# A change to a kernel

A Trainium2 kernel in Tile. Each change is traced through the code before it is run; then its result is given, and at the end why.

## The inputs

From the reference program:

~~~python
D_MODEL = 1024
BATCH = 1
SEQ = 1024
DEPTH = 1
DEC_BATCH = 8
DEC_SEQ = 1
PAST_LEN = 1024
PAGE_SIZE = 128
MLA_HEADS = 8
Q_LORA = 384
KV_LORA = 256
NOPE_DIM = 64
ROPE_DIM = 32
V_DIM = 64
ROPE_THETA = 10000.0
Q_BLOCK = 128
M_HEADS = 4
M_DIM = 128
CHUNK = 128
MLA_WIDTH = MLA_HEADS * V_DIM
MLSTM_WIDTH = M_HEADS * M_DIM
MIX_WIDTH = MLA_WIDTH + MLSTM_WIDTH
D_FF = 2816
PLE_DIM = 256
EPS = 1e-6
OFF_KV = Q_LORA
OFF_KR = OFF_KV + KV_LORA
OFF_MQ = OFF_KR + ROPE_DIM
OFF_MK = OFF_MQ + MLSTM_WIDTH
OFF_MV = OFF_MK + MLSTM_WIDTH
OFF_MO = OFF_MV + MLSTM_WIDTH
OFF_MI = OFF_MO + MLSTM_WIDTH
OFF_MF = OFF_MI + M_HEADS
IN_COLS = OFF_MF + M_HEADS
kernel_name = "hymba_mla_mlstm_macaron_step"
_first_inputs = setup_inputs
_narrow_inputs = setup_inputs
~~~

The reference program's inputs, by name, type and shape:

~~~text
x_prompt: float32 [1, 1024, 1024]
x_sample: float32 [8, 1, 1024]
p_prompt: float32 [1, 1, 1024, 256]
p_sample: float32 [1, 8, 1, 256]
cache_ckv: float32 [1, 80, 128, 256]
cache_krope: float32 [1, 80, 128, 32]
state_C: float32 [1, 8, 4, 128, 128]
state_n: float32 [1, 8, 4, 128]
state_m: float32 [1, 8, 4]
page_table: int32 [8, 8]
g_ff1: float32 [1, 1024]
w_ff1_gate: float32 [1, 1024, 2816]
w_ff1_up: float32 [1, 1024, 2816]
w_ff1_down: float32 [1, 2816, 1024]
g_mix: float32 [1, 1024]
w_in: float32 [1, 1024, 2728]
g_q: float32 [1, 384]
w_uq: float32 [1, 384, 768]
g_kv: float32 [1, 256]
w_uk: float32 [1, 256, 512]
w_uv: float32 [1, 256, 512]
b_gate_i: float32 [1, 4]
b_gate_f: float32 [1, 4]
g_attn_out: float32 [1, 512]
g_mlstm_out: float32 [1, 4, 128]
w_out: float32 [1, 1024, 1024]
g_ff2: float32 [1, 1024]
w_ff2_gate: float32 [1, 1024, 2816]
w_ff2_up: float32 [1, 1024, 2816]
w_ff2_down: float32 [1, 2816, 1024]
g_ple: float32 [1, 1024]
w_ple_gate: float32 [1, 1024, 1024]
w_ple_proj: float32 [1, 256, 1024]
g_final: float32 [1024]
~~~

## The kernel

This version passes the check below. Parts that the changes do not touch are left out, as marked.

~~~python
import heapq
from contextlib import ExitStack
import concourse.bass as bass
from concourse import mybir
from concourse._compat import with_exitstack
F32 = mybir.dt.float32
F32R = mybir.dt.float32r
I32 = mybir.dt.int32
AF = mybir.ActivationFunctionType
ALU = mybir.AluOpType
AX = mybir.AxisListType
PSUM = bass.MemoryType.PSUM
D = 1024
S = 1024
NB_S = 8
T = S + NB_S
G = 3
N = T // G
GS = [slice(g * N, (g + 1) * N) for g in range(G)]
# ... lines 20 to 26 stand in the diff
NC = S // CH
N_PAGES = 8
PAGE = 128
KV = 256
QL = 384
EPS = 1e-6
NEG = -1.0e30
RSQ = AF.Abs_reciprocal_sqrt
POOL_ADDS = 5
POOL_LO = 5
NBIG = 43
# ... lines 38 to 45 stand in the diff
LOOK = 3
LAT_FIN = 12.0
EARLY = 3
LIFT_POOL = (0, 2, 4)
WARM = 14
ACT_NORM = (1, 3, 5)
SKEW = 3
# ... lines 53 to 56 left out
MID2 = (0, 1)
# ... lines 58 to 64 left out
LAT_W = 12.0
# ... lines 66 to 72 left out
ML_GAP = 1
ML_E = 3.5
ML_E3 = 3.6
MIX_X = (2, 2)
MIX_M0 = (1, 4)
MIX_N0 = (0, 0)
# ... lines 79 to 85 stand in the diff
G_FF1, G_MIX, G_FF2, G_PLE, G_FIN, G_Q, G_KV, G_AT, G_ML = 0, 8, 16, 24, 32, 40, 43, 45, 49
class Emitter:
    def __init__(self):
        self.t = 0.0
        self.q = []
        self.n = 0
        self.gens = []
    def later(self, us, fn):
        heapq.heappush(self.q, (self.t + us, self.n, fn))
        self.n += 1
    def add(self, gen, every, delay=0.0):
        self.gens.append([gen, every, self.t + delay])
    def spend(self, us):
        self.t += us
        while self.q and self.q[0][0] <= self.t:
            heapq.heappop(self.q)[2]()
        for g in list(self.gens):
            while g[2] <= self.t:
                g[2] += g[1]
                if next(g[0], self) is self:
                    self.gens.remove(g)
                    break
    def finish(self, gen):
        for g in list(self.gens):
            if g[0] is gen:
                self.gens.remove(g)
        for _ in gen:
            pass
    def flush(self):
        while self.q:
            heapq.heappop(self.q)[2]()
@with_exitstack
def trunk(ctx: ExitStack, tc, I, O):
    nc = tc.nc
    pe, act, dve, pool, sp = nc.tensor, nc.scalar, nc.vector, nc.gpsimd, nc.sync
    em = Emitter()
# ... lines 122 to 132 left out
    def B(shape, dt=F32, p="b"):
        t = big.tile(shape, dt, tag="b", name=nm(p))
        return t
    def SC(n=N, dt=F32, rows=128, p="s"):
        t = scr.tile([rows, n], dt, tag="s", name=nm(p))
        return t
# ... lines 139 to 144 left out
    def PS(shape, p="ps"):
        t = psp.tile(shape, F32, tag="ps", name=nm(p))
        return t
# ... lines 148 to 152 left out
    def split(hi, lo, src, eng=None):
        act.copy(hi, src)
        if eng is pool:
            pool.tensor_tensor(out=lo, in0=src, in1=hi.bitcast(F32), op=ALU.subtract)
        else:
            dve.tensor_tensor(out=lo, in0=src, in1=hi.bitcast(F32), op=ALU.subtract)
    def loadw(ap, n, parts=1):
        raw = B([128, n * 128], F32, "wr")
        hi = B([128, n, 128], F32R, "wh")
        lo = B([128, n, 128], F32R, "wl")
        r3 = raw.rearrange("p (k f) -> p k f", k=n)
        m = n // parts
        for j in range(parts):
            sp.dma_start(out=raw[:, j * m * 128:(j + 1) * m * 128], in_=ap[:, j * m * 128:(j + 1) * m * 128])
            split(hi[:, j * m:(j + 1) * m, :], lo[:, j * m:(j + 1) * m, :], r3[:, j * m:(j + 1) * m, :])
        return hi, lo
    def mm3(ps, whi, wlo, xhi, xlo, first, last):
        pe.matmul(ps, whi, xhi, start=first, stop=False)
        pe.matmul(ps, whi, xlo, start=False, stop=False)
        pe.matmul(ps, wlo, xhi, start=False, stop=last)
    def mmk(ps, w, x, c):
        wh, wl = w
        n = len(x)
        for k in range(n):
            mm3(ps, wh[:, k, :], wl[:, k, :], x[k][0][:, c], x[k][1][:, c], k == 0, k == n - 1)
    class Acts:
        def __init__(self, p):
            self.p = p
            self.g = [None] * G
            self.last = None
        def alloc(self, g):
            if self.last is None:
                self.last = B([128, G, N], F32R, self.p)
            self.g[g] = [B([128, 3, N], F32R, self.p) for _ in range(5)]
        def at(self, k, lo, g):
            i = 2 * k + lo
            if i == 15:
                return self.last[:, g, :]
            return self.g[g][i // 3][:, i % 3, :]
        def outs(self, g, k0=0, n=KD):
            return [(self.at(k, 0, g), self.at(k, 1, g)) for k in range(k0, k0 + n)]
    def mmg(ps, w, x, g):
        wh, wl = w
        for k in range(KD):
            mm3(ps, wh[:, k, :], wl[:, k, :], x.at(k, 0, g), x.at(k, 1, g), k == 0, k == KD - 1)
    def newton(r, v, t):
        dve.scalar_tensor_tensor(out=t, in0=r, scalar=-0.5, in1=r, op0=ALU.mult, op1=ALU.mult)
        dve.tensor_tensor(out=t, in0=t, in1=v, op=ALU.mult)
        dve.scalar_tensor_tensor(out=r, in0=t, scalar=1.5, in1=r, op0=ALU.add, op1=ALU.mult)
    def rsqrt(v, n):
        r, t = TN([128, n], p="r"), TN([128, n], p="t")
# ... lines 204 to 216 stand in the diff
                pool.tensor_tensor(out=acc[0], in0=acc[0], in1=q, op=ALU.add)
            else:
                dve.tensor_tensor(out=acc[1], in0=acc[1], in1=q, op=ALU.add)
        if acc[1] is not None:
            dve.tensor_tensor(out=acc[0], in0=acc[0], in1=acc[1], op=ALU.add)
        return acc[0]
    def norm_r(acc, d, n, r=None):
        ps = PS([128, 512], "ns")[:, 0:n]
        pe.matmul(ps, ones, acc, start=True, stop=True)
        if r is None:
            r = SC(n, p="r")
        v, t = SC(n, p="v"), SC(n, p="t")
        act.activation(r, ps, RSQ, bias=epsc, scale=1.0 / d)
        dve.tensor_scalar(out=v, in0=ps, scalar1=1.0 / d, scalar2=EPS, op0=ALU.mult, op1=ALU.add)
        newton(r, v, t)
        return r
    def norm_b(acc, srcs, outs, g0, c, full=None):
        r = norm_r(acc, 128 * len(srcs), c.stop - c.start)
        for k, s in enumerate(srcs):
            if full is None:
                x = SC(N, p="xf")
            else:
                x = full[k][:, c]
            dve.scalar_tensor_tensor(out=x, in0=s[:, c], scalar=gc[:, g0 + k:g0 + k + 1], in1=r, op0=ALU.mult, op1=ALU.mult)
            if outs is not None:
                split(outs[k][0], outs[k][1], x, pool if k < POOL_LO else None)
    class Norm:
        def __init__(self, h, p, g0):
# ... lines 245 to 258 stand in the diff
            self.x.alloc(g)
            norm_b(self.acc.pop(g), self.h, self.x.outs(g), self.g0, GS[g])
    def pair(p):
        return (B([128, T], F32R, p + "h"), B([128, T], F32R, p + "l"))
    def units(n, early):
        out = []
        for g in range(G):
            out += [(i, g) for i in range(early)]
# ... lines 267 to 412 stand in the diff
    b32 = C([32, 2], name="b32")
    b4 = C([MH, 2], name="b4")
    def consts():
        for t, n in ((ident, "ident"), (mask_qk, "mask_qk"), (mask_st, "mask_st"), (dmask, "dmask"), (b32, "b32"), (b4, "b4")):
            sp.dma_start(out=t, in_=I[n])
# ... lines 418 to 429 stand in the diff
    def spill_h():
        for k in range(KD):
            sp.dma_start(out=hsp[k * 128:(k + 1) * 128, :], in_=h[k])
    zs = {}
    sq = C([128, 4, MH, NB_S], name="sq")
    heads = {}
    def head_evac(hd, i):
        def f(ps, c):
            if hd not in heads:
                heads[hd] = {}
            if i not in heads[hd]:
                heads[hd][i] = B([128, S], F32, "qkvo"[i] + "m")
            dst = heads[hd][i]
            n = min(c.stop, S) - c.start
            parts = [(dst[:, c.start:c.start + n], ps[:, 0:n])]
            if c.stop > S:
                parts.append((sq[:, i, hd, :], ps[:, n:n + NB_S]))
            for d, s in parts:
                if i == 1:
                    act.activation(d, s, AF.Copy, scale=KSCALE)
                elif i == 3:
                    act.activation(d, s, AF.Sigmoid)
                else:
                    dve.tensor_copy(d, s)
        return f
    def win_unit(i, g):
        for j in range(i, min(i + AHEAD_IN, 22)):
            if j not in win_w:
                load_in(j)
        ps = PS([128, N], "pz")
        mmg(ps, win_w[i], u, g)
        c = GS[g]
# ... lines 462 to 493 left out
    def gates():
# ... lines 495 to 497 left out
        for i in range(2):
            rows = slice(64 + 32 * i, 64 + 32 * i + MH)
# ... lines 500 to 549 left out
        gs = TN([MH, 2, NB_S], p="gs")
# ... lines 551 to 571 left out
        sp.dma_start(out=trig, in_=I["trig"])
# ... lines 573 to 583 left out
    def mlstm(hd):
        q, k, v, o = (heads[hd][i] for i in range(4))
        nmb = B([128, NC, CH], F32, "nmb")
        sp.dma_start(out=nmb, in_=md2[hd].partition_broadcast(128))
# ... lines 588 to 602 left out
        st = {}
# ... lines 604 to 647 left out
        for _ in range(1 + ML_GAP):
# ... lines 649 to 660 left out
        def store():
            sp.dma_start(out=O["C_p"][hd], in_=caug[:, 0:CH])
            sp.dma_start(out=O["n_p"][:, hd:hd + 1], in_=caug[:, CH:CH + 1])
            sp.dma_start(out=xd[hd], in_=x)
# ... lines 665 to 686 left out
        sp.dma_start(out=ct, in_=I["state_C"][:, :, hd, :].rearrange("b d e -> d b e"))
# ... lines 688 to 694 left out
        sp.dma_start(out=vsd[hd], in_=vs)
        vb = B([128, NB_S, 128], F32, "vb")
        sp.dma_start(out=vb, in_=vsd[hd].partition_broadcast(128))
# ... lines 698 to 712 left out
        sp.dma_start(out=O["C_s"][:, hd].rearrange("b d e -> d b e"), in_=ct)
        yield
    def mlstm_sample_out():
        sp.dma_start(out=O["n_s"], in_=nst)
# ... lines 717 to 719 left out
        pd = PS([128, n], "pd1")
        pe.matmul(pd, ones, qn, start=True, stop=True)
# ... lines 722 to 731 left out
        pe.matmul(pd2, ones, qn, start=True, stop=True)
# ... lines 733 to 735 left out
    us = units(22, EARLY)
# ... lines 737 to 770 left out
    sp.dma_start(out=cos4, in_=I["trig4"][0])
    sp.dma_start(out=sin4, in_=I["trig4"][1])
# ... lines 773 to 781 left out
    def load_q(i):
        raw = B([128, 2, 3 * 128], F32, "uq")
        sp.dma_start(out=raw, in_=I["w_uq"][2 * i:2 * i + 2].rearrange("m p f -> p m f"))
        hi, lo = (B([128, 2, 3, 128], F32R, "uqh") for _ in range(2))
# ... lines 786 to 788 left out
        def f():
            sp.dma_start(out=dst[rows, :], in_=qp[:, 0:S])
        em.later(6.0, f)
    def q_rope(r, w):
        qp = B([128, T], F32, "qr")
        for g in range(G):
            c = GS[g]
            p1, p2 = PS([128, N]), PS([128, N])
            mmk(p1, w[0], cq, c)
            mmk(p2, w[1], cq, c)
            qf, t2 = qp[:, c], SC(p="t2")
# ... lines 800 to 809 left out
        sp.dma_start(out=ukT, in_=I["w_ukT"][:, 2 * p:2 * p + 2, :])
# ... lines 811 to 832 left out
    def load_uk():
        wr = B([128, 4, 2 * 128], F32, "uk")
        sp.dma_start(out=wr, in_=I["w_uk"].rearrange("m p f -> p m f"))
        hi, lo = (B([128, 4, 2, 128], F32R, "ukh") for _ in range(2))
        split(hi, lo, wr.rearrange("p m (k f) -> p m k f", k=2))
        return hi, lo
    def load_uv():
        uvr = B([128, 2, 512], F32, "uvr")
        sp.dma_start(out=uvr, in_=I["w_uv"])
        hi, lo = (B([128, 2, 512], F32R, "uvh") for _ in range(2))
        split(hi, lo, uvr)
        return hi, lo
    def k_pair(p, w):
        for hf in range(2):
# ... lines 847 to 849 left out
            if hf == 0:
                kk = B([128, S], F32, "kk")
# ... lines 852 to 870 left out
        sp.dma_start(out=qp[0:64, :], in_=qnd[64 * hd:64 * hd + 64, :])
        sp.dma_start(out=kp[0:64, :], in_=kd[64 * hd:64 * hd + 64, :])
        sp.dma_start(out=qp[64:96, :], in_=qrd[32 * hd:32 * hd + 32, :])
# ... lines 874 to 913 left out
    def sample_attention():
        nk = C([96, 3, NB_S], name="nk")
        sp.dma_start(out=nk[:, 0, :], in_=cks[0:96, 0, :])
        sp.dma_start(out=nk[0:32, 1, :], in_=cks[96:128, 0, :])
        sp.dma_start(out=nk[32:96, 1, :], in_=cks[0:64, 1, :])
        sp.dma_start(out=nk[0:64, 2, :], in_=cks[64:128, 1, :])
# ... lines 920 to 926 left out
        sp.dma_start(out=uvr, in_=I["w_uv"])
# ... lines 928 to 944 left out
        nxt = load_t(0, 0)
        yield
        for bt in range(2):
            P = B([128, S], F32, "sP")
            for pp in range(4):
                kts = nxt
                nxt = load_t(bt, pp + 1) if pp < 3 else None
# ... lines 952 to 984 left out
            for i in range(2):
                ps = PS([128, 4, 128], "sT")
                for j in range(4):
                    pg = 4 * i + j
# ... lines 989 to 993 left out
            for pg in range(8):
# ... lines 995 to 997 left out
                elif pg == 6 and bt == 0:
                    nxt = load_t(1, 0)
# ... lines 1000 to 1063 left out
    def att_pv(hd, P, Q):
# ... lines 1065 to 1068 left out
        def tr(kb):
            j0 = max(0, kb - 4 * Q)
            ps = PS([128, 4, 128], "pT")
# ... lines 1072 to 1076 left out
            live = (slice(0, 4), slice(1, 4), slice(1, 4, 2), slice(1, 2))[j0]
            if kb % 2 == 0:
                dve.tensor_copy(px[:, live, :], ps[:, live, :])
            else:
                act.copy(px[:, live, :], ps[:, live, :])
            pxs[kb] = px
        for kb in range(SKEW):
            tr(kb)
            yield
        for kb in range(nkb):
            if kb + SKEW < nkb:
                tr(kb + SKEW)
            yield
            j0 = max(0, kb - 4 * Q)
            px = pxs.pop(kb)
            v = vtok[kb][:, 64 * hd:64 * hd + 64]
            for i, p0 in enumerate(PV_LIVE[j0]):
                if p0 < 2:
                    pe.matmul(po[64 * i:64 * i + 64, p0 * 128:256], v, px[:, 2 * i + p0:2 * i + 2, :].rearrange("p j q -> p (j q)"),
                              start=kb == 0, stop=kb == nkb - 1 - i)
            px = None
        r0 = 64 * (hd % 2)
        t = aT[hd // 2][r0:r0 + 64, 512 * Q:512 * Q + 512].rearrange("p (j q) -> p j q", j=4)
        act.copy(t[:, 0:4:3, :], po[0:64].rearrange("p (j q) -> p j q", j=2))
# ... lines 1101 to 1133 stand in the diff
        for hd in range(MH):
            x = B([128, NC, CH], F32, "xr")
            sp.dma_start(out=x, in_=xd[hd])
            xm.append(x)
    def mix_m(g):
        c0, c1 = g * N // CH, min((g + 1) * N - 1, S - 1) // CH + 1
        o = g * N - c0 * CH
        n = min((g + 1) * N, S) - g * N
        for hd in range(MH):
            gcol = gc[:, G_ML + hd:G_ML + hd + 1]
            ps = PS([128, 512], "hT")
            for c in range(c0, c1):
                pe.transpose(ps[:, (c - c0) * CH:(c - c0 + 1) * CH], xm[hd][:, c, :], ident)
            parts = [(ps[:, o:o + n], 0, n)]
            if g == G - 1:
                parts.append((xs[:, hd * NB_S:(hd + 1) * NB_S], n, N))
            for src, a, b in parts:
                hh, hl = mixin.at(4 + hd, 0, g)[:, a:b], mixin.at(4 + hd, 1, g)[:, a:b]
# ... lines 1152 to 1158 stand in the diff
        wo[m] = loadw(I["w_out"][m], KD)
        h.append(B([128, T], F32, "h2"))
        sp.dma_start(out=h[m], in_=hsp[m * 128:(m + 1) * 128, :])
    def out_unit(m, g):
        for j in range(m, min(m + AHEAD, KD)):
            if j not in wo:
                load_o(j)
        if g == 0:
            wh, wl = wo[m]
            pm, pa = PS([128, N], "wom"), PS([128, N], "woa")
            for ps, k0 in ((pm, 4), (pa, 0)):
                for k in range(k0, k0 + 4):
                    mm3(ps, wh[:, k, :], wl[:, k, :], mixin.at(k, 0, g), mixin.at(k, 1, g), k == k0, k == k0 + 3)
            t = SC(p="wt")
            dve.tensor_tensor(out=t, in0=pa, in1=accs[0], op=ALU.mult)
            dve.tensor_tensor(out=h[m][:, GS[g]], in0=pm, in1=h[m][:, GS[g]], op=ALU.add)
            (pool if m in WO_POOL else dve).tensor_tensor(out=h[m][:, GS[g]], in0=h[m][:, GS[g]], in1=t, op=ALU.add)
        else:
            ps = PS([128, N], "wo")
            mmg(ps, wo[m], mixin, g)
            dve.tensor_tensor(out=h[m][:, GS[g]], in0=ps, in1=h[m][:, GS[g]], op=ALU.add)
        if g == G - 1:
            wo[m] = None
        em.spend(3.5)
    items = [(hd, Q) for hd in range(HEADS) for Q in range(2)]
    Ps = {}
    def scores():
        for n, (hd, Q) in enumerate(items):
# ... lines 1187 to 1205 left out
    for _ in vs:
# ... lines 1207 to 1210 left out
    def at(left, i):
        if (left, i) == MIX_X:
            mix_x()
        if (left, i) == MIX_M0:
            mixin.alloc(0)
            mix_m(0)
        if (left, i) == MIX_N0:
            load_o(0)
            load_o(1)
            for k, (hi, lo) in enumerate(mixin.outs(0, 0, 4)):
                x = SC(p="xf")
                dve.tensor_scalar(out=x, in0=aT[k][:, GS[0]], scalar1=gc[:, G_AT + k:G_AT + k + 1], scalar2=None, op0=ALU.mult)
                split(hi, lo, x, pool if k < 2 else None)
            accs.append(norm_a(aT, GS[0]))
        if (left, i) == MIX_B0:
            accs[0] = norm_r(accs[0], 512, N)
        if (left, i) == MIX_M1:
            mixin.alloc(1)
            mix_m(1)
        if (left, i) in OUT_AT:
            out_unit(OUT_AT.index((left, i)), 0)
    accs = []
    for n, (hd, Q) in enumerate(items):
        pv = att_pv(hd, Ps.pop(n), Q)
        steps = SKEW + 1 + 4 * Q + 4
        left = len(items) - 1 - n
        for i, _ in enumerate(pv):
            em.spend(0.6)
            at(left, i)
            while done < 4 * (n + 1) + LEAD + 4 * (i + 1) / steps:
                next(sc)
                done += 1
    for g in em.gens:
        for _ in g[0]:
            pass
    em.gens = []
    em.flush()
    qps = kT = vtok = None
    mixin.alloc(2)
    for m in range(len(OUT_AT), KD):
        out_unit(m, 0)
        for g in (1, 2):
            if m == MIX_A[g - 1]:
                accs.append(norm_a(aT, GS[g]))
            if m == MIX_B[g - 1]:
                norm_b(accs[g], aT, mixin.outs(g, 0, 4), G_AT, GS[g])
        if m == MIX_M2:
# ... lines 1258 to 1287 stand in the diff
        for j in range(m, min(m + LOOK, KD)):
            if j not in wp:
                load_p(j)
        i = g * KD + m
        for j in range(len(pjs), min(i + PJ, G * KD)):
            pj = SC(p="pj")
            act.dma_start(out=pj, in_=ppd[j % KD * 128:(j % KD + 1) * 128, GS[j // KD]])
            pjs.append(pj)
        pj = pjs[i]
        pjs[i] = None
        pg = PS([128, N], "pl")
        mmg(pg, wp[m], xp, g)
        s = SC(p="sg")
        act.activation(s, pg, AF.Sigmoid)
        if i == G * KD - 1:
            act.activation(warm, epsc, RSQ)
        dve.tensor_tensor(out=s, in0=s, in1=pj, op=ALU.mult)
        dve.tensor_tensor(out=h[m][:, c], in0=h[m][:, c], in1=s, op=ALU.add)
        q = SC(p="sq")
# ... lines 1307 to 1309 left out
        elif m < KD - 1:
            pool.tensor_tensor(out=fin[g], in0=fin[g], in1=q, op=ALU.add)
        else:
            last[g] = q
        if m in POOL_FIN:
            act.mul(h[m][:, c], h[m][:, c], gc[:, G_FIN + m:G_FIN + m + 1])
        em.spend(3.5)
    fin, last, pjs = {}, {}, []
    def final(g):
        c = GS[g]
        ps = PS([128, 512], "ns")[:, 0:N]
        pe.matmul(ps, ones, fin[g], start=True, stop=False)
        pe.matmul(ps, ones, last[g], start=False, stop=True)
        r, v, t = SC(p="r"), SC(p="v"), SC(p="t")
        act.activation(r, ps, RSQ, bias=epsc, scale=1.0 / D)
        dve.tensor_scalar(out=v, in0=ps, scalar1=1.0 / D, scalar2=EPS, op0=ALU.mult, op1=ALU.add)
        newton(r, v, t)
        for m in FIN_ORDER:
            if m in POOL_FIN:
                pool.tensor_tensor(out=h[m][:, c], in0=h[m][:, c], in1=r, op=ALU.mult)
            else:
                dve.scalar_tensor_tensor(out=h[m][:, c], in0=h[m][:, c], scalar=gc[:, G_FIN + m:G_FIN + m + 1], in1=r, op0=ALU.mult, op1=ALU.mult)
        def out():
            for m in FIN_ORDER:
                sp.dma_start(out=O["y"][m * 128:(m + 1) * 128, c], in_=h[m][:, c])
        em.later(8.0, out)
    for g in range(G):
        for m in range(KD):
            ple_unit(m, g)
        em.later(LAT_FIN if g < G - 1 else 0.0, lambda g=g: final(g))
    em.flush()
def _layout(x):
    import numpy as np
    f = {k: np.asarray(v) for k, v in x.items()}
    def tiles(w):
        k, n = w.shape
        return np.ascontiguousarray(w.reshape(k // 128, 128, n // 128, 128).transpose(2, 1, 0, 3).reshape(n // 128, 128, k))
    a = {}
    a["xT"] = np.ascontiguousarray(np.concatenate([f["x_prompt"][0], f["x_sample"][:, 0]], 0).T)
    a["peT"] = np.ascontiguousarray(np.concatenate([f["p_prompt"][0, 0], f["p_sample"][0, :, 0]], 0).T)
# ... lines 1350 to 1356 stand in the diff
    gi = [mi + j % 4 for j in range(32)]
    gf = [mi + 4 + j % 4 for j in range(32)]
    cols = [kr + j for j in range(32)] + [kr + (j + 16) % 32 for j in range(32)] + gi + gf
    cols += [QL + j for j in range(KV)] + [j for j in range(QL)]
    for hd in range(4):
        for i in range(4):
            cols += [mq + i * 512 + hd * 128 + j for j in range(128)]
    a["w_in"] = tiles(f["w_in"][0][:, cols])
# ... lines 1365 to 1370 left out
    a["w_uq"] = tiles(f["w_uq"][0][:, cols])
    a["w_uk"] = tiles(f["w_uk"][0])
    a["w_uv"] = np.ascontiguousarray(f["w_uv"][0].reshape(2, 128, 512).transpose(1, 0, 2))
    a["w_ukT"] = np.ascontiguousarray(f["w_uk"][0].reshape(256, 8, 64).transpose(2, 1, 0))
    a["w_out"] = tiles(f["w_out"][0])
    a["w_pg"] = tiles(f["w_ple_gate"][0])
    a["w_pp"] = tiles(f["w_ple_proj"][0])
    g = [f[n].reshape(-1, 128) for n in ("g_ff1", "g_mix", "g_ff2", "g_ple", "g_final", "g_q", "g_kv", "g_attn_out", "g_mlstm_out")]
    a["gcols"] = np.ascontiguousarray(np.concatenate(g, 0).T)
    ck, cr = f["cache_ckv"][0], f["cache_krope"][0]
    a["cN"] = np.ascontiguousarray(ck.reshape(-1, KV))
    ct = np.concatenate([ck, cr], -1).transpose(0, 2, 1)
    n = ct.shape[0]
    a["cT"] = np.ascontiguousarray(ct.reshape(n, 3, 96, 128).transpose(0, 2, 1, 3).reshape(n * 96, 384))
    a["state_C"] = np.ascontiguousarray(f["state_C"][0].transpose(0, 2, 1, 3))
    a["state_n"] = np.ascontiguousarray(f["state_n"][0].transpose(2, 1, 0))
    a["state_m"] = np.ascontiguousarray(f["state_m"][0].T)
    a["page_table"] = np.ascontiguousarray(f["page_table"].reshape(-1))
    bi, bf = f["b_gate_i"][0], f["b_gate_f"][0]
# ... lines 1390 to 1425 left out
def kernel(**inputs):
# ... lines 1427 to 1431 left out
    I = {k[3:]: nc.dram_tensor(k, v.shape, mybir.dt.from_np(v.dtype), kind="ExternalInput").ap() for k, v in arrays.items()}
# ... lines 1433 to 1437 left out
~~~

## The check

Each version is built for the chip and then run in the instruction-level simulator with its race detector on. The run must end, and the outputs must be finite and agree with the reference within bounds. A version can fail by a data race, a semaphore race, a deadlock, NaN or inf, wrong values, a read of memory that it has not written, or a refusal by the build. The simulator fills memory that was never written with NaN and refuses most reads of bytes that still belong to an earlier tile. Tile gives a tile its slot at its first write; tiles of one tag take their slots in the order in which the code first writes them, while other ready work may be reordered; a deadlock over slots is found when the kernel is built. The race detector takes semaphore waits and drains, with what follows from them, as order. Queue order serves between TensorE's matmuls and transposes, except in the row-tile case below; on another engine it does not order a compute instruction's write after an earlier compute instruction's read, whatever the distance. It also counts as data races, when nothing orders them, two engines on one PSUM bank and 32-partition quadrant, reads included; two matmuls from different row tiles of one tiling mode into one bank and quadrant; and two Pool instructions in which different Q7 cores both read or both write the same 16 partitions, the cores being counted from each operand's start partition. A wait on an engine's compute instruction covers its earlier compute instructions. Most reads of SBUF or PSUM bytes last written under another tensor's name are refused, padding included.

## Change 1, to the kernel above

~~~diff
--- before.py
+++ after.py
@@ -20,7 +20,12 @@
 KD = D // 128
 D_FF = 2816
 NF = D_FF // 128
-FBLOCKS = [5, 5, 5, 5, 2]
+QN = T // 4
+QS = [slice(q * QN, (q + 1) * QN) for q in range(4)]
+HC = 2 * QN
+NPAIR = NF // 2
+NCH = 2 * NPAIR
+AHEAD_D = 5
 HEADS = 8
 MH = 4
 CH = 128
@@ -38,8 +43,9 @@
 LAT_B = 5.0
 LAT_IN = (5.0, 4.0, 12.0)
 LAT_P = (5.0, 5.0, 20.0)
-AH_IN = {(1, 0): (0,), (1, 1): (1,), (2, 1): (2,)}
-AH_P = {(1, 0): (0,), (1, 1): (1,), (2, 0): (2,), (2, 1): (3,)}
+AH_IN = {(3, 12): (0,), (4, 4): (1,), (4, 12): (2,)}
+PL_A, PL_B = 13, 5
+AH_P = {(3, 12): (0,), (4, 4): (1,), (4, 10): (2,), (4, 16): (3,)}
 POOL_FIN = (1, 3, 5)
 FIN_ORDER = (0, 1, 2, 4, 3, 6, 5, 7)
 PJ = 2
@@ -79,7 +85,6 @@
 MIX_B0 = (0, 7)
 MIX_M1 = (0, 3)
 SA_E, SA_D = 4.5, 14.0
-PP_E, PP_D = 3.5, 33.0
 TSIM = True
 SCALE = 96.0 ** -0.5
 KSCALE = 128.0 ** -0.5
@@ -204,13 +209,13 @@
         act.activation(r, v, RSQ)
         newton(r, v, t)
         return r
-    def norm_a(srcs, c):
+    def norm_a(srcs, c, adds=POOL_ADDS):
         n = c.stop - c.start
         acc = [None, None]
         for i, s in enumerate(srcs):
             q = SC(n, p="sq")
             act.activation(q, s[:, c], AF.Square)
-            j = 0 if i < POOL_ADDS else 1
+            j = 0 if i < adds else 1
             if acc[j] is None:
                 acc[j] = q
             elif j == 0:
@@ -245,14 +250,6 @@
             self.h, self.g0 = h, g0
             self.x = Acts(p)
             self.acc = {}
-            self.r = {}
-        def lift(self, g, k):
-            x = SC(p="xf")
-            dve.tensor_scalar(out=x, in0=self.h[k][:, GS[g]], scalar1=gc[:, self.g0 + k:self.g0 + k + 1], scalar2=None, op0=ALU.mult)
-            hi, lo = self.x.outs(g, k, 1)[0]
-            split(hi, lo, x, pool if k in LIFT_POOL else None)
-        def scale(self, g, r):
-            self.r[g] = norm_r(self.acc.pop(g), D, N, r)
         def a(self, g):
             self.acc[g] = norm_a(self.h, GS[g])
         def b(self, g):
@@ -267,146 +264,345 @@
         for i in range(early, n):
             out += [(i, g) for g in range(G)]
         return out
-    def ffn(h, nrm, wg, wu, wd, nxt, order, begin, mid, ahead, lat, aheads, late={}):
-        xn = nrm.x
-        w = {}
-        hid = {}
-        outs = []
-        f0 = 0
-        def load(f, parts=1):
-            w[f] = [loadw(x[f], KD, parts) for x in (wg, wu)]
-            hid[f] = pair("hd")
-        def unit(f, g):
-            if f not in w:
-                load(f)
-            c = GS[g]
-            hp = hid[f]
-            pg = PS([128, N], "pg")
-            pu = PS([128, N], "pu")
-            mmg(pg, w[f][0], xn, g)
-            if (f, g) in mid:
-                mid[f, g](load)
-            mmg(pu, w[f][1], xn, g)
-            em.spend(7.0)
-            def out():
-                s = SC(p="si")
-                if g in nrm.r:
-                    dve.tensor_tensor(out=s, in0=pg, in1=nrm.r[g], op=ALU.mult)
-                    act.activation(s, s, AF.Silu)
-                    pool.tensor_tensor(out=s, in0=s, in1=nrm.r[g], op=ALU.mult)
+    def operands(at, rr, g0, hf, x):
+        raw = {}
+        def put(n, src):
+            hi, lo = B([128, 4, QN], F32R, "xh"), B([128, 4, QN], F32R, "xl")
+            split(hi, lo, src)
+            x[n] = (hi, lo)
+        for n, kh, j in (("b11", 0, 0), ("b21", 1, 0), ("b12", 0, 1), ("b22", 1, 1)):
+            q = 2 * hf + j
+            t = raw[n] = B([128, 4, QN], F32, "xf")
+            for k in range(4):
+                kk = 4 * kh + k
+                dve.scalar_tensor_tensor(out=t[:, k, :], in0=at(kk, q), scalar=gc[:, g0 + kk:g0 + kk + 1], in1=rr[:, QS[q]], op0=ALU.mult, op1=ALU.mult)
+            put(n, t)
+            yield
+        t = None
+        for n, a, b in (("t1", "b12", "b11"), ("t3", "b22", "b12"), ("t2", "b22", "b11"), ("t4", "b21", "b22")):
+            o = "b22" if n == "t2" else "b21" if n == "t4" else b
+            dve.tensor_tensor(out=raw[o], in0=raw[a], in1=raw[b], op=ALU.subtract)
+            put(n, raw[o])
+            if n == "t3":
+                raw.pop("b12")
+            if n == "t2":
+                raw.pop("b11")
+            yield
+        raw.clear()
+    def weights(ap, j, plain):
+        r1, r2 = (B([128, 2, 512], F32, "wr") for _ in range(2))
+        sp.dma_start(out=r1.rearrange("p a f -> p (a f)"), in_=ap[2 * j])
+        sp.dma_start(out=r2.rearrange("p a f -> p (a f)"), in_=ap[2 * j + 1])
+        rr = [r1, r2]
+        del r1, r2
+        def work():
+            r1, r2 = rr
+            rr.clear()
+            a11, a12, a21, a22 = r1[:, 0], r1[:, 1], r2[:, 0], r2[:, 1]
+            o = {}
+            def put(names, src):
+                hi, lo = B([128, 2, 512], F32R, "wh"), B([128, 2, 512], F32R, "wl")
+                split(hi, lo, src)
+                for i, n in enumerate(names):
+                    o[n] = (hi[:, i], lo[:, i])
+            yield o
+            if plain:
+                put(("p0", "p1"), r1)
+                yield
+                put(("p2", "p3"), r2)
+                return
+            put(("b11", "b21"), r1)
+            s1 = B([128, 512], F32, "ws")
+            dve.tensor_tensor(out=s1, in0=a21, in1=a22, op=ALU.add)
+            dve.tensor_tensor(out=a21, in0=a11, in1=a21, op=ALU.subtract)
+            dve.tensor_tensor(out=a11, in0=s1, in1=a11, op=ALU.subtract)
+            dve.tensor_tensor(out=a12, in0=a12, in1=a11, op=ALU.subtract)
+            yield
+            put(("t2", "b22"), r1)
+            r1 = a11 = a12 = None
+            yield
+            hl = B([128, 2, 512], F32R, "wa")
+            split(hl[:, 0], hl[:, 1], s1)
+            o["t1"] = (hl[:, 0], hl[:, 1])
+            s1 = None
+            yield
+            put(("t3", "t4"), r2)
+        return work
+    def ffn(build, X, pre, part, resid, h, nxt, ahead, lat, aheads):
+        W = [I["wg" + part], I["wu" + part]]
+        wd = I["wd" + part]
+        hidd = tc.dram_tile([NF, 128, T], F32, name="hid" + part)
+        wraw, ops, gens = pre
+        def want(i):
+            if i < NCH and i not in wraw and i not in gens:
+                wraw[i] = weights(W[i % 2], i // 2, i < 2)
+        def ready(i, steps=9):
+            if i >= NCH:
+                return
+            if i not in gens:
+                want(i)
+                gens[i] = wraw.pop(i)()
+                ops[i] = next(gens[i])
+            for _ in range(steps):
+                if next(gens[i], gens) is gens:
+                    break
+        def mm(ps, w, x, first, last):
+            (whi, wlo), (xhi, xlo) = w, x
+            for k in range(4):
+                c = slice(k * 128, (k + 1) * 128)
+                pe.matmul(ps, whi[:, c], xhi[:, k, :], start=first and k == 0, stop=False, skip_group_check=True)
+                pe.matmul(ps, whi[:, c], xlo[:, k, :], start=False, stop=False, skip_group_check=True)
+                pe.matmul(ps, wlo[:, c], xhi[:, k, :], start=False, stop=last and k == 3, skip_group_check=True)
+            em.spend(1.43)
+        gs = [None, None]
+        def store(i, hf, o):
+            pool.dma_start(out=hidd[i - 1:i + 1, :, hf * HC:(hf + 1) * HC].rearrange("a p c -> p a c"),
+                           in_=o.rearrange("p (a q) n -> p a (q n)", a=2))
+        def plain(i, hf):
+            o = B([128, 4, QN], F32, "hp" if i % 2 else "gs")
+            for q in range(2):
+                for a in range(2):
+                    ps = PS([128, QN], "cp")
+                    for kh in range(2):
+                        mm(ps, ops[i]["p%d" % (2 * a + kh)], X[hf][("b1", "b2")[kh] + "12"[q]], kh == 0, kh == 1)
+                    d = o[:, 2 * a + q]
+                    if i % 2 == 0:
+                        act.activation(d, ps, AF.Silu)
+                    else:
+                        dve.tensor_tensor(out=d, in0=ps, in1=gs[hf][:, 2 * a + q], op=ALU.mult)
+                yield
+            if i % 2 == 0:
+                gs[hf] = o
+            else:
+                gs[hf] = None
+                X[hf].pop("b12")
+                store(i, hf, o)
+            if hf == 1:
+                ops.pop(i)
+        def chain(i):
+            up = i % 2
+            last = i == NCH - 1
+            b1, b2, b3, o, c1, u2, u3 = ([None, None] for _ in range(7))
+            def product(ps, n, first, lst):
+                for hf in range(2):
+                    mm(ps[hf], ops[i][n], X[hf][n], first, lst)
+                    yield hf
+                ops[i].pop(n)
+                if last:
+                    for hf in range(2):
+                        X[hf].pop(n)
+            for hf in range(2):
+                b1[hf] = PS([128, QN], "c1")
+            for hf in product(b1, "b11", True, True):
+                o[hf] = B([128, 4, QN], F32, "hp" if up else "gs")
+                c1[hf] = SC(QN, p="c1")
+                act.copy(c1[hf], b1[hf])
+            for hf in range(2):
+                b2[hf] = PS([128, QN], "c2")
+            for hf in product(b2, "b21", True, True):
+                dve.tensor_tensor(out=o[hf][:, 0], in0=b2[hf], in1=c1[hf], op=ALU.add)
+                if not up:
+                    act.activation(o[hf][:, 0], o[hf][:, 0], AF.Silu)
+                b2[hf] = c1[hf] = None
+            ready(i + 1, 1)
+            for hf in product(b1, "t2", False, True):
+                u2[hf] = SC(QN, p="u2")
+                act.copy(u2[hf], b1[hf])
+            for hf in range(2):
+                b3[hf] = PS([128, QN], "c3")
+            for hf in product(b3, "t1", True, True):
+                pass
+            for hf in product(b1, "t3", False, True):
+                u3[hf] = SC(QN, p="u3")
+                act.copy(u3[hf], b1[hf])
+                dve.tensor_tensor(out=o[hf][:, 3], in0=b3[hf], in1=u3[hf], op=ALU.add)
+                if not up:
+                    act.activation(o[hf][:, 3], o[hf][:, 3], AF.Silu)
+                u3[hf] = None
+            ready(i + 1, 1)
+            for hf in product(b1, "t4", False, True):
+                if up:
+                    dve.tensor_tensor(out=o[hf][:, 2], in0=b1[hf], in1=gs[hf][:, 2], op=ALU.mult)
                 else:
-                    act.activation(s, pg, AF.Silu)
-                p = SC(p="hp")
-                dve.tensor_tensor(out=p, in0=s, in1=pu, op=ALU.mult)
-                split(hp[0][:, c], hp[1][:, c], p)
-            outs.append(out)
-            while len(outs) > late.get((f, g), 0):
-                outs.pop(0)()
-            if g == G - 1:
-                w[f] = None
-        def down(m, g, dw, fs):
-            c = GS[g]
-            pd = PS([128, N], "pd")
-            mmk(pd, dw, [hid[f] for f in fs], c)
-            dve.scalar_tensor_tensor(out=h[m][:, c], in0=pd, scalar=0.5, in1=h[m][:, c], op0=ALU.mult, op1=ALU.add)
-            em.spend(0.44 * len(fs))
-        begin(w, hid)
-        for bi, fb in enumerate(FBLOCKS):
-            fs = list(range(f0, f0 + fb))
-            if bi == 0:
-                us = order + [(f, g) for f in fs[max(i for i, _ in order) + 1:] for g in range(G)]
-            else:
-                us = [(f, g) for f in fs for g in range(G)]
-            if bi < len(FBLOCKS) - 1:
-                for f, g in us:
-                    unit(f, g)
-                for m in range(KD):
-                    dw = loadw(wd[m][:, f0 * 128:(f0 + fb) * 128], fb)
-                    for g in range(G):
-                        down(m, g, dw, fs)
-            else:
-                for f in fs:
-                    load(f)
-                dws = []
-                for m4 in range(0, KD, 4):
-                    raw = B([128, 4, fb * 128], F32, "wr")
-                    sp.dma_start(out=raw, in_=wd[m4:m4 + 4, :, f0 * 128:(f0 + fb) * 128].rearrange("m p f -> p m f"))
-                    wh, wl = (B([128, 4, fb, 128], F32R, p) for p in ("wh", "wl"))
-                    split(wh, wl, raw.rearrange("p m (k f) -> p m k f", k=fb))
-                    for m in range(4):
-                        dws.append((wh[:, m], wl[:, m]))
-                wh = wl = raw = None
-                def close(g, ms):
-                    for m in ms:
-                        down(m, g, dws[m], fs)
-                    if ms[-1] == KD - 1:
-                        nxt.a(g)
-                        em.later(lat[g], lambda: nxt.b(g))
-                def halves(g):
-                    unit(fs[0], g)
-                    if g:
-                        close(g - 1, range(4))
-                    for i in aheads.get((g, 0), ()):
-                        ahead(i)
-                    unit(fs[1], g)
-                    xn.g[g] = None
-                    for i in aheads.get((g, 1), ()):
-                        ahead(i)
-                    if g:
-                        close(g - 1, range(4, KD))
-                for g in range(G):
-                    halves(g)
-                xn.last = None
-                close(G - 1, range(KD))
-            for f in fs:
-                hid[f] = None
-            f0 += fb
+                    act.activation(o[hf][:, 2], b1[hf], AF.Silu)
+                b1[hf] = None
+            ready(i + 1, 1)
+            for hf in product(b3, "b22", False, True):
+                dve.tensor_tensor(out=o[hf][:, 1], in0=b3[hf], in1=u2[hf], op=ALU.add)
+                b3[hf] = u2[hf] = None
+                if not up:
+                    act.activation(o[hf][:, 1], o[hf][:, 1], AF.Silu)
+                    gs[hf] = o[hf]
+                else:
+                    for a, b in ((0, 2), (3, 4)):
+                        dve.tensor_tensor(out=o[hf][:, a:b], in0=o[hf][:, a:b], in1=gs[hf][:, a:b], op=ALU.mult)
+                    gs[hf] = None
+                    store(i, hf, o[hf])
+                o[hf] = None
+            ops.pop(i)
+            ready(i + 1)
+            want(i + 2)
+        ready(0)
+        ready(1)
+        steps = {(0, 0): [2, 0], (1, 0): [2, 2], (0, 1): [2, 2], (1, 1): [2, 2]}
+        build(2)
+        for hf in range(2):
+            for i in range(2):
+                for _, n in zip(plain(i, hf), steps[i, hf]):
+                    build(n)
+            if hf == 0:
+                want(2)
+        build(99)
+        ready(2)
+        want(3)
+        for i in range(2, NCH):
+            chain(i)
+        passes = [(0, (0, 1)), (0, (2,)), (1, (0,)), (1, (1,)), (1, (2,))]
+        seq = [(p, f) for p in range(len(passes)) for f in range(NF)]
+        wdh, hid = {}, {}
+        def load_wd(mh, p):
+            raw = B([128, 2, 512], F32, "wr")
+            sp.dma_start(out=raw, in_=wd[2 * p:2 * p + 2, :, mh * 512:(mh + 1) * 512].rearrange("f p c -> p f c"))
+            hi, lo = (B([128, 2, 512], F32R, x) for x in ("wh", "wl"))
+            split(hi, lo, raw)
+            wdh[mh, p] = (hi, lo)
+        def load_hid(p, g, t):
+            n = min(3, NF - 3 * t)
+            raw = B([128, 3, N], F32, "hr")
+            sp.dma_start(out=raw[:, 0:n], in_=hidd[3 * t:3 * t + n, :, GS[g]].rearrange("f p c -> p f c"))
+            hi, lo = (B([128, 3, N], F32R, x) for x in ("hh", "hl"))
+            split(hi[:, 0:n], lo[:, 0:n], raw[:, 0:n])
+            hid[p, g, t] = (hi, lo)
+        def load_h(m):
+            h.append(B([128, T], F32, "h"))
+            sp.dma_start(out=h[m], in_=resid(m))
+        loads = []
+        for n, (p, f) in enumerate(seq):
+            mh, gset = passes[p]
+            if f % 2 == 0 and (p == 0 or passes[p - 1][0] != mh):
+                loads.append((n, lambda mh=mh, f=f: load_wd(mh, f // 2)))
+            if f % 3 == 0:
+                for g in gset:
+                    loads.append((n, lambda p=p, g=g, f=f: load_hid(p, g, f // 3)))
+            if p in (0, 2) and f % 2 == 1 and 10 < f < 18:
+                loads.append((n + AHEAD_D, lambda m=4 * (p // 2) + (f - 11) // 2: load_h(m)))
+        for n, (p, f) in enumerate(seq):
+            mh, gset = passes[p]
+            while loads and loads[0][0] <= n + AHEAD_D:
+                loads.pop(0)[1]()
+            if f == 0:
+                acc = {(m, g): PS([128, N], "pd") for m in range(4) for g in gset}
+            whi, wlo = wdh[mh, f // 2]
+            for m in range(4):
+                c = slice(m * 128, (m + 1) * 128)
+                for g in gset:
+                    hi, lo = hid[p, g, f // 3]
+                    mm3(acc[m, g], whi[:, f % 2, c], wlo[:, f % 2, c], hi[:, f % 3, :], lo[:, f % 3, :], f == 0, f == NF - 1)
+                    if f == NF - 1:
+                        t = h[4 * mh + m][:, GS[g]]
+                        dve.scalar_tensor_tensor(out=t, in0=acc.pop((m, g)), scalar=0.5, in1=t, op0=ALU.mult, op1=ALU.add)
+            whi = wlo = hi = lo = None
+            if f % 2 == 1 and gset[-1] == G - 1:
+                wdh.pop((mh, f // 2))
+            if f % 3 == 2 or f == NF - 1:
+                for g in gset:
+                    hid.pop((p, g, f // 3))
+            em.spend(1.9 * len(gset))
+            for i in aheads.get((p, f), ()):
+                ahead(i)
+            if f == NF - 1 and mh == 1:
+                g = gset[0]
+                nxt.a(g)
+                em.later(lat[g], lambda g=g: nxt.b(g))
     ones = C([128, 128], name="ones")
     dve.memset(ones, 1.0)
     epsc = C([128, 1], name="epsc")
     dve.memset(epsc, EPS)
-    h = [B([128, T], F32, "h") for _ in range(KD)]
-    def load_x(g, k0=0, n=KD):
-        for k in range(k0, k0 + n):
-            sp.dma_start(out=h[k][:, GS[g]], in_=I["xT"][k * 128:(k + 1) * 128, GS[g]])
-    n1 = Norm(h, "xn", G_FF1)
+    h = []
     warm = C([128, 1], name="warm")
     gc = C([128, 53], name="gc")
     mask_qk = C([128, 512], name="mask_qk")
     qzr = C([128, 3 * NB_S * 32], name="qz")
-    def begin(w, hid):
-        act.activation(warm, epsc, RSQ)
-        pw = PS([128, 128], "pw")
-        for i in range(WARM):
-            pe.matmul(pw, ones, ones, start=i == 0, stop=i == WARM - 1)
+    ppd = tc.dram_tile([D, T], F32, name="ppd")
+    def ple_proj():
+        raws, pep = [], []
+        for j in range(2):
+            t = B([128, T], F32, "pe")
+            sp.dma_start(out=t, in_=I["peT"][j * 128:(j + 1) * 128, :])
+            raw = B([128, 4, 256], F32, "wr")
+            sp.dma_start(out=raw, in_=I["w_pp"][4 * j:4 * j + 4].rearrange("m p f -> p m f"))
+            raws.append(raw)
+            pep.append((pair("pe"), t))
         sp.dma_start(out=gc, in_=I["gcols"])
-        load_x(0, 0, 2)
-        for k in range(2):
-            n1.lift(0, k)
-        w0 = [loadw(I["wg1"][0], KD, 2)]
-        load_x(0, 2, KD - 2)
-        for k in range(2, KD):
-            n1.lift(0, k)
-        w0.append(loadw(I["wu1"][0], KD))
-        w[0] = w0
-        hid[0] = pair("hd")
-        load_x(1)
-        for k in range(KD):
-            n1.lift(1, k)
-        n1.a(0)
-        load_x(2)
-        for k in range(KD):
-            n1.lift(2, k)
-    def more(load):
-        n1.a(1)
-        load(1)
-        n1.a(2)
-    n1.x.alloc(0)
-    n1.x.alloc(1)
-    n1.x.alloc(2)
-    rs = [mask_qk[:, 0:N], qzr[:, 0:N], qzr[:, N:2 * N]]
-    mid1 = {(0, 0): more, (0, 2): lambda _: (n1.scale(0, rs[0]), n1.scale(1, rs[1])), (1, 0): lambda _: n1.scale(2, rs[2])}
-    late1 = {(0, 0): 1, (0, 1): 2, (0, 2): 2}
+        for pp, t in pep:
+            split(pp[0], pp[1], t)
+        pep = [x[0] for x in pep]
+        t = None
+        wjs = []
+        for m4 in range(2):
+            wj = [B([128, 4, 2, 128], F32R, "wj") for _ in range(2)]
+            split(wj[0], wj[1], raws[m4].rearrange("p m (k f) -> p m k f", k=2))
+            wjs.append(wj)
+        raws.clear()
+        raw = None
+        yield
+        for m in range(KD):
+            wj = wjs[m // 4]
+            t = B([128, T], F32, "pj")
+            for g in range(G):
+                ps = PS([128, N], "pj")
+                mmk(ps, (wj[0][:, m % 4], wj[1][:, m % 4]), pep, GS[g])
+                act.copy(t[:, GS[g]], ps)
+                if g == G - 1:
+                    pool.dma_start(out=ppd[m * 128:(m + 1) * 128, :], in_=t)
+                yield
+    act.activation(warm, epsc, RSQ)
+    pw = PS([128, 128], "pw")
+    for i in range(WARM):
+        pe.matmul(pw, ones, ones, start=i == 0, stop=i == WARM - 1)
+    pl = ple_proj()
+    next(pl)
+    rows = [None, None]
+    def load_rows(hf):
+        rows[hf] = [B([128, 2, HC], F32, "xr") for _ in range(4)]
+        for i in range(4):
+            sp.dma_start(out=rows[hf][i], in_=I["xT"][256 * i:256 * i + 256, hf * HC:(hf + 1) * HC].rearrange("(k p) c -> p k c", k=2))
+    def row(k, q):
+        return rows[q // 2][k // 2][:, k % 2, (q % 2) * QN:(q % 2 + 1) * QN]
+    r1 = B([128, T], F32, "rr")
+    def stat1(q):
+        acc = norm_a([row(k, q) for k in range(KD)], slice(0, QN), 3)
+        return lambda: norm_r(acc, D, QN, r1[:, QS[q]])
+    load_rows(0)
+    pre1 = ({0: weights(I["wg1"], 0, True), 1: weights(I["wu1"], 0, True)}, {}, {})
+    load_rows(1)
+    X1 = [{}, {}]
+    st = [stat1(q) for q in range(2)]
+    for _ in range(PL_A):
+        next(pl, None)
+    for f in st:
+        f()
+    g1 = [operands(row, r1, G_FF1, hf, X1[hf]) for hf in range(2)]
+    next(g1[0])
+    next(g1[0])
+    for _ in range(PL_B):
+        next(pl, None)
+    st = [stat1(q) for q in range(2, 4)]
+    for _ in pl:
+        pass
+    for f in st:
+        f()
+    st = f = None
+    done1 = [2]
+    def build1(n):
+        for _ in range(n):
+            i = done1[0]
+            order = (0, 0, 0, 0, 1, 1, 1, 1, 0, 0, 0, 0, 1, 1, 1, 1)
+            if i < len(order):
+                next(g1[order[i]])
+                if i == 7:
+                    rows[0] = rows[1] = None
+                done1[0] += 1
     ident = C([128, 128], name="ident")
     mask_st = C([128, 128], name="mask_st")
     dmask = C([128, 2, 8], name="dmask")
@@ -418,12 +614,10 @@
         for j in range(2):
             sp.dma_start(out=qzr[:, j * 384:(j + 1) * 384], in_=I["mask_qk"][:, 0:384])
     nu = Norm(h, "u", G_MIX)
-    first = [(0, 0), (1, 0), (0, 1), (1, 1), (0, 2), (1, 2)]
     win_w = {}
     def load_in(i):
         win_w[i] = loadw(I["w_in"][i], KD)
-    ffn(h, n1, I["wg1"], I["wu1"], I["wd1"], nu, [(0, 0), (0, 1), (0, 2)], begin, mid1, load_in, LAT_IN, AH_IN, late1)
-    n1 = None
+    ffn(build1, X1, pre1, "1", lambda m: I["xT"][m * 128:(m + 1) * 128, :], h, nu, load_in, LAT_IN, AH_IN)
     u = nu.x
     em.later(CONST_LAT, consts)
     hsp = tc.dram_tile([D, T], F32, name="hsp")
@@ -1101,33 +1295,8 @@
         act.copy(t[:, 1:3, :], po[64:128].rearrange("p (j q) -> p j q", j=2))
         pts.clear()
         yield
-    ppd = tc.dram_tile([D, T], F32, name="ppd")
-    def ple_proj():
-        pep = []
-        for k in range(2):
-            t = B([128, T], F32, "pe")
-            sp.dma_start(out=t, in_=I["peT"][k * 128:(k + 1) * 128, :])
-            pp = pair("pe")
-            split(pp[0], pp[1], t)
-            pep.append(pp)
-        for m4 in range(4):
-            raw = B([128, 2, 256], F32, "wr")
-            sp.dma_start(out=raw, in_=I["w_pp"][2 * m4:2 * m4 + 2].rearrange("m p f -> p m f"))
-            wj = B([128, 2, 4, 128], F32R, "wj")
-            split(wj[:, 0], wj[:, 1], raw.rearrange("p m (k f) -> p (m k) f", k=2))
-            yield
-            for i in range(2):
-                m = 2 * m4 + i
-                for g in range(G):
-                    ps = PS([128, N], "pj")
-                    mmk(ps, (wj[:, 0, 2 * i:2 * i + 2], wj[:, 1, 2 * i:2 * i + 2]), pep, GS[g])
-                    t = SC(p="pj")
-                    act.copy(t, ps)
-                    em.later(6.0, lambda m=m, g=g, t=t: sp.dma_start(out=ppd[m * 128:(m + 1) * 128, GS[g]], in_=t))
-                    yield
     em.add(mlstm_sample_out(), 5.0)
     em.add(sample_attention(), SA_E, SA_D)
-    em.add(ple_proj(), PP_E, PP_D)
     mixin = Acts("mx")
     xm = []
     def mix_x():
@@ -1152,7 +1321,6 @@
                 act.activation(hh, src, AF.Copy, scale=gcol)
                 dve.scalar_tensor_tensor(out=hl, in0=src, scalar=gcol, in1=hh.bitcast(F32), op0=ALU.mult, op1=ALU.subtract)
         em.spend(1.4)
-    n2 = Norm(None, "xn", G_FF2)
     wo = {}
     h = []
     def load_o(m):
@@ -1258,30 +1426,45 @@
             mix_m(2)
             xm.clear()
     aT = None
-    n2.h = h
     mixin.g[0] = None
-    n2.a(0)
-    em.later(LAT_W, lambda: n2.b(0))
+    X2 = [{}, {}]
+    r2 = B([128, T], F32, "rr")
+    hsp2 = tc.dram_tile([D, T], F32, name="hsp2")
+    stat = {0: norm_a(h, GS[0])}
+    h2 = list(h)
+    g2 = [operands(lambda k, q: h2[k][:, QS[q]], r2, G_FF2, hf, X2[hf]) for hf in range(2)]
+    done2 = [0]
+    def build2(n):
+        for _ in range(n):
+            i = done2[0]
+            order = (0, 0, 0, 0, 1, 1, 1, 1, 0, 0, 0, 0, 1, 1, 1, 1)
+            if i < len(order):
+                next(g2[order[i]])
+                if i == 7:
+                    h2.clear()
+                done2[0] += 1
+    em.later(LAT_W, lambda: norm_r(stat.pop(0), D, N, r2[:, GS[0]]))
     for m in range(KD):
         out_unit(m, 1)
     mixin.g[1] = None
-    n2.a(1)
-    em.later(LAT_B, lambda: n2.b(1))
+    stat[1] = norm_a(h, GS[1])
+    em.later(LAT_B, lambda: norm_r(stat.pop(1), D, N, r2[:, GS[1]]))
     for m in range(KD):
         out_unit(m, 2)
+        if m in (2, 4, 5, 6):
+            build2(1)
     mixin = None
-    n2.a(2)
-    def begin2(w, hid):
-        for f in range(2):
-            w[f] = [loadw(I[x][f], KD) for x in ("wg2", "wu2")]
-            hid[f] = pair("hd")
-    mid2 = {MID2: lambda _: n2.b(2)}
+    stat[2] = norm_a(h, GS[2])
+    for k in range(KD):
+        pool.dma_start(out=hsp2[k * 128:(k + 1) * 128, :], in_=h[k])
+    h = []
+    pre2 = ({i: weights(I[x], 0, True) for i, x in enumerate(("wg2", "wu2"))}, {}, {})
+    em.later(LAT_B, lambda: norm_r(stat.pop(2), D, N, r2[:, GS[2]]))
     npl = Norm(h, "xp", G_PLE)
     wp = {}
     def load_p(j):
         wp[j] = loadw(I["w_pg"][j], KD)
-    ffn(h, n2, I["wg2"], I["wu2"], I["wd2"], npl, first, begin2, mid2, load_p, LAT_P, AH_P)
-    n2 = None
+    ffn(build2, X2, pre2, "2", lambda m: hsp2[m * 128:(m + 1) * 128, :], h, npl, load_p, LAT_P, AH_P)
     xp = npl.x
     def ple_unit(m, g):
         c = GS[g]
@@ -1350,7 +1533,7 @@
     for i in "12":
         a["wg" + i] = tiles(f[f"w_ff{i}_gate"][0])
         a["wu" + i] = tiles(f[f"w_ff{i}_up"][0])
-        a["wd" + i] = tiles(f[f"w_ff{i}_down"][0])
+        a["wd" + i] = np.ascontiguousarray(f[f"w_ff{i}_down"][0].reshape(NF, 128, D))
     kr = QL + KV
     mq = kr + 32
     mi = mq + 2048
~~~

### Trace

1. The diff in order.
- Constants: `FBLOCKS` goes; `QN` = 1032/4 = 258, `QS`, `HC` = 516, `NPAIR` = 11, `NCH` = 22 and `AHEAD_D` = 5 come. The `AH_*` keys become (pass, f).
- `norm_a` takes `adds`. `Norm` loses `lift` and `scale`.
- `operands`, `weights` and a new `ffn` use tag "b" tiles, PSUM tag "ps" and a DRAM tile `hidd`.
- The prologue runs `ple_proj` first, then `load_rows`, `r1`, `stat1` and `build1`. The late `ple_proj` is removed.
- The tail of the mix gets `r2`, `hsp2`, `g2`, `build2` and `pre2`. `wd` is laid out as [22, 128, 1024].

2. Does the seven-product algebra hold? `weights` puts A11 and A12 under "b11" and "b21". It then forms s1 = A21+A22, a21 = A11-A21, a11 = s1-A11 and a12 = A12-a11. `operands` forms t1 = B12-B11, t3 = B22-B12, t2 = B22-t1 and t4 = B21-t2. In `chain`, `b1` holds P1, then +t2, +t3, +t4. `b3` holds t1, then +b22. Slot 0 is A11B11+A12B21, slot 3 is U3+P5, slot 2 is U3 plus A22(B21-t2), and slot 1 is P5+P3+u2. These are C11, C22, C21 and C12, matching `"p (a q) n -> p a (q n)"`. The values are right.

3. Does reading `b1` in mid-group lose the sum? Only "b11" has `first` true, with start at k = 0. The later products never set start. The Trainium skill's PSUM page allows a synchronised read inside an accumulation group, and ScalarE and VectorE leave the written bits alone. A tile of 258 fp32 is 1032 bytes, under one 2 KiB bank, and `b1`, `b2`, `b3` are six separate tiles. Closed.

4. Down projection: pass 0 has `acc` for 4 m by 2 g, eight banks; later passes have four. `hid` covers three f at a time, and for t = 7 only `n` = 1 is loaded and only `f % 3` = 0 is read. Could the h entry with key n+5 block later loads? At n = 11 its key 16 pops, and the key-12 entries pop behind it, before f = 12. h[0..3] are loaded at f = 11, 13, 15, 17 and used at f = 21. In pass 2, m = 4..7 follow alike. The `wd` rows f give lhsT [128, 128] per m. Closed.

5. Are the new operands legal? GpSimd issues plain fp32 DMAs from SBUF and subtracts in SBUF only; PSUM is read by `act` and `dve`. Matmul widths are 258 and 344. `plain` has two yields, and `zip` asks it a third time before its list ends, so `store` runs. Closed.

6. Tag "b" slots: the generator gets eight `next` calls (order has eight zeros and eight ones) and stops at its eighth yield, before `raw.clear()`. Raw "b21" and "b22" of each half therefore stay referenced through `g1`. Whether a live Python reference keeps a slot is not shown. The printed lines do not settle a deadlock, so this stays a possible risk.

7. Who writes `r1` before the first reads? `stat1(0)` and `stat1(1)` are closed by `f()` before `next(g1[0])`, which reads QS[0]. `stat1(2)` and `stat1(3)` are run by the second `f()` loop before `build1` reaches half 1. All 1032 columns of `r1` are written in time. `gc` is loaded inside the first `next(pl)`. Closed.

8. Who writes `r2`? There are three writers, all deferred: `em.later(LAT_W, ...)` for GS[0] = 0:344, `em.later(LAT_B, ...)` for GS[1] = 344:688, and `em.later(LAT_B, ...)` for GS[2] = 688:1032. `LAT_W` is 12.0 and `LAT_B` is 5.0. A deferred function runs only when `em.spend` moves the clock.

9. First reads of `r2`: in the g = 2 loop `if m in (2, 4, 5, 6): build2(1)` makes four calls, i = 0..3, all `order` 0. They read q = 0 and 1, columns 0:516. GS[0] was due 12 us into the g = 1 loop, which spends 28 us. GS[1] was due 5 us into the g = 2 loop, and by m = 2 three units have spent 10.5 us. Both are written first. Closed, and `done2` is now 4.

10. What comes next? `stat[2] = norm_a(h, GS[2])` follows, then the DMAs to `hsp2`, `pre2`, `em.later(LAT_B, lambda: norm_r(stat.pop(2), ...))`, `Norm`, and `ffn(build2, ...)`. None of these calls `em.spend`. Inside `ffn`, the closures are followed by `ready(0)` and `ready(1)`, which build plain weights by `split` and do not spend. Then comes `build(2)`. The first `em.spend(1.43)` is in `mm`, reached only in `plain(0, 0)` after that.

11. So what does `build(2)` read? Here i = 4 and 5, and `order[4]` = `order[5]` = 1, so `g2[1]` with hf = 1 runs. Its first item is ("b11", 0, 0): q = 2·1+0 = 2. The line is `dve.scalar_tensor_tensor(..., in1=rr[:, QS[q]], ...)` with QS[2] = 516:774. Columns 516:688 come from GS[1] and are written. Columns 688:774, 86 per partition, belong to GS[2], whose `norm_r` is still in the queue.

12. Could anything else supply those bytes? `r2` is a fresh "b" tile whose only writers are the three `norm_r` calls. Could dependency tracking place the read after the write? The read is issued first in program order, so the later write is ordered after the read. Nothing makes the read wait for data issued after it. The second item, "b21", reads the same columns. The first FFN escapes because `done1` starts at 2, so its `build(2)` takes i = 2, 3 from half 0, and `r1` is complete.

13. Is the timing such that 5 us might already have elapsed? The due time is the current clock plus 5, set after the last `out_unit`, and the clock does not move before `build(2)`. The order is fixed in the emission and does not depend on the schedule.

14. Weighing: the algebra, banks and down passes close. The slot pressure from step 6 is only possible. The read of `r2[:, 688:774]` before its writer is certain on every schedule. Its slot was never written under this name and carries either NaN fill or an earlier tile's bytes, so the forecast is a refused read of unwritten memory in the second FFN's setup.

Verdict before the run: it reads memory that it has not written, or goes out of bounds (chance of passing: 6 in 100).

### Result

The version read memory that it had not written, or went out of bounds.

~~~text
RuntimeError: Attempt to read data for sbuf tensor rr_2396_14679 (id: 1706) accessed memory that's potentially conflicting with
  - mx_2268_14098 (line 139, id: 1618)
~~~

## Trying a fix

Steps 8 to 12 found this fault. The message's `rr_2396_14679` is `r2`; the bytes read still belong to `mx_2268_14098`, a tile of `mixin`, because the third deferred `norm_r` is issued only after `build(2)`. That `norm_r` must be issued before `ffn`; `r1` is already complete.

~~~diff
--- before.py
+++ after.py
@@ -1460,5 +1460,5 @@
     h = []
     pre2 = ({i: weights(I[x], 0, True) for i, x in enumerate(("wg2", "wu2"))}, {}, {})
-    em.later(LAT_B, lambda: norm_r(stat.pop(2), D, N, r2[:, GS[2]]))
+    norm_r(stat.pop(2), D, N, r2[:, GS[2]])
     npl = Norm(h, "xp", G_PLE)
     wp = {}
~~~

The direct call writes columns 688:1032 of `r2` before `ffn` is entered, so every read of QS[2] and QS[3] follows its writer. It adds no tile and frees the accumulator sooner, but it moves one PSUM tile earlier in slot order. The failing version already built, which weighs against a deadlock from step 6. The remaining risk is a race or a wrong value later in the second FFN that this stop hid. Chance of passing: 80 in 100.

The patched version passed the check.

The run confirms that the direct call cures the read: it passed the whole check, though it was not run on a chip. It gives up the 5 us delay in issue, so the `ones` matmul of the third `norm_r` is now emitted before the first plain products. "must be issued before `ffn`" is too strong: before `build(2)` inside `ffn` would also do. `build2` still counts relatively.

## Why change 1 failed

The deciding rule, data written before it is read, comes from the code and the message. Before the change the third group's `n2.b(2)` was a direct call, hung on `MID2` = (0, 1), so it came ahead of the first unit of group 2 whatever the clock said. A chip, not run, would be harmed: the write is issued after the read, so old bytes would scale columns 688:774 of the second FFN's input.

The trace in hindsight. Steps 10 and 11 decided it, and both hold: no clock movement before `build(2)`, then columns 688:774. Recounted, 774 − 688 = 86, 3 × 3.5 = 10.5 and 8 × 3.5 = 28 hold. Step 8 is false in "A deferred function runs only when `em.spend` moves the clock": `flush` pops the queue too, though no flush lies between. Step 14 is false in "Its slot was never written under this name": columns 0:688 were already written under it; only 688:1032 were not. Step 6's slot doubt is settled: the failing version built and reached the simulator, and the patched version, which also stops each generator after eight calls, passed. No deciding step rested on left-out lines.

To carry over. Where a tile is filled by deferred calls on an emission clock and consumed by a step counter, work out the counter on entry to each shared call, whether it is relative or a total, and whether the clock has passed the last writer's due time.
